# A change to a kernel

A Trainium2 kernel in raw Bass. Each change is traced through the code before it is run; then its result is given, and at the end why.

## The inputs

From the reference program:

~~~python
D_MODEL = 1024
BATCH = 1
SEQ = 256
DEPTH = 2
CHUNK = 64
EPS = 1e-6
ROPE_BASE = 10000.0
RET_HEADS = 4
RET_DIM = 128
RET_VDIM = 128
ATT_HEADS = 8
ATT_DIM = 64
ATT_LEFT_CHUNKS = 8
REL_CLIP = 128
REL_SIZE = CHUNK - 1 + REL_CLIP + 1
SB_HEADS = 16
SB_DIM = 64
SB_BLOCK = 128
N_EXPERTS = 16
N_GROUPS = 4
TOP_K = 2
D_EXPERT = 512
N_EVEN = (DEPTH + 1) // 2
N_ODD = DEPTH // 2
RET_W = RET_HEADS * RET_DIM
RET_VW = RET_HEADS * RET_VDIM
ATT_W = ATT_HEADS * ATT_DIM
EVEN_IN = 2 * RET_W + 2 * RET_VW + 3 * ATT_W
EVEN_MIX = RET_VW + ATT_W
EVEN_SPLITS = (RET_W, 2 * RET_W, 2 * RET_W + RET_VW, 2 * RET_W + 2 * RET_VW,
               2 * RET_W + 2 * RET_VW + ATT_W, 2 * RET_W + 2 * RET_VW + 2 * ATT_W)
SB_W = SB_HEADS * SB_DIM
ODD_IN = 3 * SB_W
HEAD_DIM = 64
ROPE_DIM = HEAD_DIM // 4
ROPE_THETA = 500000.0
Q_BLOCK = 128
FOX_HEADS = D_MODEL // (2 * HEAD_DIM)
NSA_HEADS = D_MODEL // (2 * HEAD_DIM)
NSA_KV_GROUPS = 2
NSA_HPG = NSA_HEADS // NSA_KV_GROUPS
def setup_inputs(seed=0):
    out = dict(first_inputs(seed))
    for name, value in second_inputs(seed + 1).items():
        if name != "x":
            out[name + "_2"] = value
    return out
def setup_inputs(seed=0):
    import zlib
    import numpy as np
    out = dict(_drawn_inputs(seed))
    spreads = {}
    factors = {'att_q_norm_g': 8.0,
     'att_k_norm_g': 3.837,
     'ev_cmp_pos_k_2': 29.431,
     'ev_cmp_pos_v_2': 4.089,
     'od_lambda_2': 8.0,
     'od_subln_g_2': 64.0,
     'att_rel_bias': 3.241}
    for name, (base, spread) in spreads.items():
        noise = np.random.default_rng([zlib.crc32(name.encode()), seed]).standard_normal(out[name].shape)
        drawn = base * np.exp(spread * noise) if base else spread * noise
        out[name] = __import__('jax').numpy.asarray(drawn.astype(out[name].dtype))
    for name, factor in factors.items():
        out[name] = (out[name] * factor).astype(out[name].dtype)
    return out
~~~

## The kernel

This version passes the check below. Parts that the changes do not touch are left out, as marked.

~~~python
import concourse.bass as bass
from concourse import mybir
from contextlib import ExitStack
import numpy as np
F32 = mybir.dt.float32
F32R = mybir.dt.float32r
I32 = mybir.dt.int32
ALU = mybir.AluOpType
ACT = mybir.ActivationFunctionType
AX = mybir.AxisListType
S, D = 256, 1024
TB = S // 128
KD = D // 128
CHUNK = 64
RET_HEADS, RET_DIM = 4, 128
ATT_HEADS = 8
HD = 64
EXPERTS, GROUPS, PER_GROUP, D_EXP = 16, 4, 4, 512
D_FF = 2816
EVEN_IN, ODD_IN, EV_IN, OD_IN = 3584, 3072, 2848, 3072
# ... lines 21 to 26 left out
NEG = -1.0e30
EPS = 1e-6
# ... lines 29 to 35 stand in the diff
EV_ORDER = [3, 4, 5, 0, 1, 2]
class Count:
    def __init__(self, sem, at=0):
        self.sem, self.at, self.n = sem, at, 0
    def up(self):
        self.n += 1
        return self.sem, 1
    def now(self):
        return self.sem, self.at + self.n
class Plan:
    def __init__(self):
        self.tiles, self.chunks, self.turns, self.splits = [], [], {}, []
        self.pe_tiles = self.halves = 0
        self.evac = {"act": 0, "dve": 0}
# ... lines 50 to 52 left out
    def tile(self, user="pe", split=True):
        n = len(self.tiles)
        self.loads[n % RING] += 16
        t = dict(n=n, slot=n % RING, loaded=self.loads[n % RING], user=user, size=TILE)
        if user == "pe":
            t["order"] = self.pe_tiles
            self.pe_tiles += 1
            if split:
                t["split"] = len(self.splits)
                self.splits.append(n)
        else:
            t["order"] = self.others[user]
            self.others[user] += 1
        self.tiles.append(t)
        return n
    def tiles_of(self, count, **kind):
        return [self.tile(**kind) for _ in range(count)]
    def chunk(self, tile, last, evac):
# ... lines 71 to 75 left out
        self.evac[evac] += 1
        self.chunks.append(dict(q=len(self.chunks), tile=tile, ready=ready, evac=evac, done=self.evac[evac]))
# ... lines 78 to 80 left out
        self.n_turns += items
# ... lines 82 to 98 stand in the diff
            group(name, evac, min(512, cols - 512 * j))
    def ada(count):
        for _ in range(count):
            st["ada"].append(p.tiles_of(2, user="ada"))
    def mem():
        st["mem"].append(p.tile(user="mem"))
    def experts(l):
        st[f"moe{l}"] = p.tiles_of(PASSES * PASS_TILES)[0]
    def feed_forward(l):
        st[f"ffn{l}"] = p.tiles_of(3 * FFN_STEPS)[0]
        p.evac["dve"] += 4
    def cross(l):
        t = p.tile()
        st[f"caq{l}"] = (t, [p.chunk(t, i == 1, "act") for i in range(2)])
        t = p.tile()
        st[f"cao{l}"] = (t, [p.chunk(t, i == 3, "dve") for i in range(4)])
    ada(ADA_FIRST)
    for l in range(2):
# ... lines 117 to 132 stand in the diff
    proj("odd_out", D, "dve")
    p.turn("a1h2", KD)
    experts(1)
    for j in EV_ORDER:
        if j == EV_ORDER[-1]:
            st["cmp"] = p.tiles_of(2, split=False)
        group("ev_in", "act", min(512, EV_IN - 512 * j), then=mem if j == EV_ORDER[1] else lambda: None)
# ... lines 140 to 153 left out
def build(nc, a, out):
    plan, st = make_plan()
    tiles, chunks, turns = plan.tiles, plan.chunks, plan.turns
    ctx = ExitStack()
    with ctx:
# ... lines 159 to 175 left out
        GB = sb("row_gains", [128, 3, D])
# ... lines 177 to 180 left out
        CS = sb("constants", [128, a["consts"].shape[1]])
# ... lines 182 to 186 left out
        AG = sb("qk_norm_gains", [128, 3])
# ... lines 188 to 211 left out
        FLAG = sb("overflow_flag", [128, 2], I32)
        FILL = sb("fill", [128, 128], F32R)
        ident, ones = CS[:, 0:128], CS[:, 256:384]
        before = CS[:, 128:256]
        strict = CS[:, 128:512]
        upto = CS[:, 512:640]
        after = CS[:, 640:768]
# ... lines 219 to 235 left out
        ACC = [GB[:, 2, 512 * i:512 * (i + 1)] for i in range(2)]
        SCRF = SCR[:, :, :].rearrange("p a n -> p (a n)")
        PS = ctx.enter_context(nc.psum_tensor("banks", [128, 8, 512], F32))
# ... lines 239 to 252 left out
        ada_used, ada_summed = sem("ada_weights_used"), sem("ada_sums_copied")
        mem_used, mem_taken = sem("mem_weights_used"), sem("mem_keys_values_taken")
        mod_ready = sem("mod_in_psum")
        mod_taken = sem("mod_taken")
# ... lines 257 to 260 left out
        consts_loaded, more_loaded, late_loaded = sem("consts_loaded"), sem("more_loaded"), sem("late_loaded")
# ... lines 262 to 275 left out
        a0_turned, a0_taken = sem("a0_pairs_transposed"), sem("a0_pairs_taken")
        ret_scores, ret_decayed = sem("retention_scores"), sem("retention_decayed")
# ... lines 278 to 286 left out
        scales_ready, gains_loaded, b1_mixed = sem("scales_ready"), sem("gains_loaded"), sem("b1_mixed")
# ... lines 288 to 292 left out
        gates_loaded = sem("gate_biases_loaded")
# ... lines 294 to 329 left out
        def cols(w, lo, n, k0=0, k=KD):
            return w.rearrange("(k p) n -> p k n", p=128)[:, k0:k0 + k, lo:lo + n]
# ... lines 332 to 338 left out
            s = tiles[n]["split"]
# ... lines 340 to 441 left out
        def diff_probs_at(t, i):
            at = (2 * (t % 2) + i) * 384
# ... lines 444 to 450 stand in the diff
            def free(n, i):
                if n >= RING:
# ... lines 453 to 455 left out
                    elif old["user"] == "pe":
                        eng.wait_ge(weights_used, old["order"] + 1)
                    else:
                        eng.wait_ge({"ada": ada_used, "mem": mem_used}[old["user"]], old["order"] + 1)
            def load_half(n, i, src, k):
                width = src.shape[-1]
                dst = half_of(slot(n), i, k * width).rearrange("p (k n) -> p k n", n=width)
                eng.dma_start(dst, src[:, i * k // 2:(i + 1) * k // 2, :]).then_inc(w_loaded[n % RING][i], 16)
            def load(n, src, k):
                for i in range(2):
                    free(n, i)
                    load_half(n, i, src, k)
            def group(ts, w, lo, width=512):
# ... lines 469 to 489 stand in the diff
                loaded_mems[0] += 1
            def stream(name, w, n):
                for j, (ts, _) in enumerate(st[name]):
                    group(ts, w, 512 * j, min(512, n - 512 * j))
            mats = {"g": "exp_w_gate", "u": "exp_w_up", "d": "exp_w_down"}
            def expert_source(l, kind, group, e, half):
                w = a[mats[kind]][l].rearrange("(g e) (k p) n -> g e p k n", e=PER_GROUP, p=128)
                steps = 2 if kind == "d" else 4
                return w[group, e, :, half * steps:(half + 1) * steps, :]
            def expert_slot(ap, kind):
                return ap.rearrange("p (k n) -> p k n", k=2 if kind == "d" else 4)
            def experts(l):
                base = st[f"moe{l}"]
                first_split = tiles[base]["split"]
                for n in range(base - RING, base):
                    if "split" in tiles[n]:
                        eng.wait_ge(split_ready, 2 * tiles[n]["split"] + 2)
                    else:
                        eng.wait_ge({"ada": ada_used, "mem": mem_used}[tiles[n]["user"]], tiles[n]["order"] + 1)
                with eng.Fori(0, PASSES) as g:
                    for i, (kind, e) in enumerate(PASS_ORDER):
                        for half in range(2):
                            n = base + 2 * i + half
                            src = expert_source(l, kind, g, e, half)
# ... lines 514 to 516 left out
            def overflow(l):
                base = st[f"moe{l}"]
                eng.wait_ge(plan_ready, 2 * l + 1)
                over = eng.value_load(FLAG[0:1, 0:1], min_val=0, max_val=1)
                group = eng.value_load(FLAG[0:1, 1:2], min_val=0, max_val=GROUPS - 1)
                with eng.If(over == 1):
                    eng.wait_ge(split_ready, 2 * (tiles[base + PASSES * PASS_TILES + SPLITS - 1]["split"] + 1))
                    for i, (kind, e) in enumerate(PASS_ORDER):
                        for half in range(2):
                            n = 2 * i + half
                            if n >= RING:
                                eng.wait_ge(ovf[l]["used"], n - RING + 1)
                            eng.dma_start(expert_slot(slot(n), kind), expert_source(l, kind, group, e, half))\
                                .then_inc(ovf_loaded[l][n % RING], 16)
                    eng.wait_ge(ovf[l]["used"], PASS_TILES)
            def feed_forward(l):
# ... lines 533 to 540 left out
                first_split = tiles[base]["split"]
                with eng.Fori(0, (FFN_STEPS - 1) // 2) as it:
                    for j in range(6):
                        n = base + 2 + j
                        src, k = source(j % 3, it * 2 + 1 + j // 3)
                        for x in range(2):
                            eng.wait_ge(split_ready, 2 * (first_split + 2 + j - RING) + x + 1 + it * 12)
                            load_half(n, x, src, k)
                load(base + 3 * FFN_STEPS - 1, down[FFN_STEPS - 1], 2)
            def cross(l):
                load(st[f"caq{l}"][0], cols(a["ca_wq_2"][l], 0, 256), KD)
# ... lines 552 to 572 stand in the diff
            mem()
            stream("odd_out", a["odd_w_out"][0], D)
            experts(1)
            for j, (ts, _) in enumerate(st["ev_in"]):
                lo = 512 * EV_ORDER[j]
                width = min(512, EV_IN - lo)
                if j == 5:
                    for i, w in enumerate(("ev_cmp_w1_k_2", "ev_cmp_w1_v_2")):
                        load(st["cmp"][i], a[w][0].rearrange("(k p) n -> p k n", p=128), 16)
# ... lines 582 to 601 left out
        def _(eng):
# ... lines 603 to 610 left out
                eng.wait_ge(split_ready, 2 * (tiles[n]["split"] + 1))
            def products(dst, steps, start=True, stop=True, fresh=None, **kw):
                for i, ((lh, ll), (rh, rl)) in enumerate(steps):
                    if fresh is not None:
                        fresh(i)
                    first, last = start and i == 0, stop and i == len(steps) - 1
# ... lines 617 to 641 left out
            def turns_taken(name):
                first, items = turns[name]
                for e in range(2):
                    eng.wait_ge(turn_taken[e], (first + items) // 2)
            def bank_free(q):
                if q >= 4:
                    eng.wait_ge(copied[chunks[q - 4]["evac"]], chunks[q - 4]["done"])
# ... lines 649 to 684 left out
            def chunk(q, steps, fresh=None):
                bank_free(q)
                finish_chunk(products(B[4 + q % 4][:, 0:steps[0][1][0].shape[-1]], steps, fresh=fresh), q)
            def group(ts, qs, n, fresh, halfway=None):
                for i, t in enumerate(ts):
                    if i and halfway is not None:
                        halfway()
                    split(t)
                    wh, wl = [ap.rearrange("p (k n) -> p k n", k=4) for ap in
                              (high(tiles[t]["split"])[:, 0:4 * n], low(tiles[t]["split"])[:, 0:4 * n])]
                    for tb, q in enumerate(qs):
                        if i == 0:
                            bank_free(q)
                        wait = None if fresh is None or tb else lambda k: fresh(4 * i + k)
                        mm = products(B[4 + q % 4][:, 0:n], [(tokens(4 * i + k, tb), (wh[:, k, :], wl[:, k, :]))
                                                             for k in range(4)], start=i == 0, stop=i == 1, fresh=wait)
                        if i == 1:
                            finish_chunk(mm, q)
                    if i == 0:
                        mm.then_inc(*used.up())
            def project(name, width=lambda j: 512, between=lambda j: None, fresh=None, halfway=lambda j: None):
                for j, (ts, qs) in enumerate(st[name]):
                    group(ts, qs, width(j), None if j else fresh, lambda: halfway(j))
                    between(j)
            def ada_part(j, i, bank):
                t = st["ada"][j][i]
                loaded(t)
                w = slot(t).rearrange("p (k n) -> p k n", k=4)
                for k in range(4):
                    mm = eng.matmul(B[bank][32 * k:32 * (k + 1), :], CF[:, 4 * i + k:4 * i + k + 1].to_broadcast([128, 32]),
                                    w[:, k, :], start=i == 0, stop=i == 1, skip_group_check=True)
                mm.then_inc(ada_used, 1)
            def ada_parts(j, bank):
                for i in range(2):
                    ada_part(j, i, bank)
            def modulate(j, bank, after=0, at=0):
                acc, bank = ACC[j % 2], B[bank]
                eng.wait_ge(ada_summed, j + 1)
                if after:
                    eng.wait_ge(mod_taken, after)
                if (j % 12) // 2 in (2, 5):
                    mm = eng.matmul(bank[:, :], one_in_32.to_broadcast([128, 128]), acc, start=True, stop=True)
                else:
                    for i in range(4):
                        mm = eng.matmul(bank[:, at + i:at + i + 1], acc[:, i * 128:(i + 1) * 128], one_in_32,
                                        start=True, stop=True)
                mm.then_inc(mod_ready, 1)
# ... lines 732 to 751 left out
            def attention(pairs, between=lambda t: None, first=lambda t: None):
                n, u0, o0 = len(pairs.items), pairs.first, pairs.first_out
                nb = len(pairs.out_banks)
                for t in range(n + 2):
                    if t < n:
# ... lines 757 to 760 left out
                        for tb in range(TB):
                            last = len(heads[0]["scores"][tb]) - 1
# ... lines 763 to 949 left out
            def experts(l):
# ... lines 951 to 959 left out
                eng.wait_ge(mod_taken, 16 + 8 * l)
                first_split = tiles[base]["split"]
# ... lines 962 to 972 left out
                with eng.If(over == 1):
# ... lines 974 to 978 left out
                    eng.wait_ge(ovf[l]["y_high"], 1)
# ... lines 980 to 995 stand in the diff
            turn_normed("a0h1")
            P0 = pview(EVEN_IN)
            def turn_a0(x, at):
                if x >= 2:
                    eng.wait_ge(a0_taken, x - 1)
# ... lines 1001 to 1005 left out
            def retention_scores(h):
                b, kT, qT = B[(2, 3, 0, 1)[h]], QK[:, 4 + h, :], QK[:, h, :]
                eng.matmul(b[:, 0:256], kT[:, 0:128], qT, start=True, stop=True)
# ... lines 1009 to 1040 stand in the diff
                        retention_scores(h)
            project("even_in", fresh=by_pair, between=in_even, halfway=within_even)
# ... lines 1043 to 1054 stand in the diff
                        for tb in range(TB):
                            at = S * (k % 2) + 128 * tb
                            block, by = of_normed(k, tb)
                            mm = eng.transpose(B[2 + k // 2][:, at:at + 128], block, by)
                        if k % 2:
# ... lines 1060 to 1075 stand in the diff
            experts(0)
            eng.wait_ge(moe["multiplied"], 2)
            mem_steps(16, 5)
# ... lines 1079 to 1092 stand in the diff
            eng.wait_ge(copied["act"], chunks[st["odd_in"][-1][1][-1]]["done"])
            stay_busy(0, 4)
            turn("a1qk", lambda i, tb: P1[:, tb, i * 128:(i + 1) * 128])
            turns_taken("a1qk")
# ... lines 1097 to 1108 left out
            for t in range(STICKS + 2):
# ... lines 1110 to 1134 left out
                if t in (1, 3, 5, 7):
                    if t > 1:
                        eng.wait_ge(mod_taken, 20 + t // 2)
# ... lines 1138 to 1141 left out
            eng.wait_ge(mod_taken, 24)
# ... lines 1143 to 1243 left out
            def feed_forward(l):
# ... lines 1245 to 1247 left out
                s0, f0 = tiles[base]["split"], FFN_STEPS * l
# ... lines 1249 to 1259 left out
                def down(wait, n, s, first, last):
# ... lines 1261 to 1283 left out
                end = base + 3 * FFN_STEPS - 1
# ... lines 1285 to 1296 left out
            project("od_in", fresh=features_of_x(busy=0), halfway=within_od,
                    between=lambda j: None if j else eng.wait_ge(mem_taken, 4))
# ... lines 1299 to 1310 left out
        def _(eng):
# ... lines 1312 to 1317 left out
            for dst, src in ((CS[:, :], a["consts"]), (GM[:, :, :], a["gains_fm"]), (ABF[:, :, :], a["ada_b_fm"])):
                eng.dma_start(dst, src).then_inc(consts_loaded, 16)
            eng.dma_start(X[:, :, :], a["x"].rearrange("b (t p) d -> p (b t) d", p=128)).then_inc(x_loaded, 16)
            at_split, parts = [0], [0]
            def splits(end):
                while at_split[0] < end:
                    s = at_split[0]
                    at_split[0] += 1
                    t = tiles[plan.splits[s]]
                    for i in range(2):
                        eng.wait_ge(w_loaded[t["slot"]][i], t["loaded"])
                        if s >= SPLITS and i == 0:
                            eng.wait_ge(weights_used, tiles[plan.splits[s - SPLITS]]["order"] + 1)
                        eng.activation(half_of(high(s), i, t["size"]), half_of(slot(t["n"]), i, t["size"]), ACT.Copy)\
                           .then_inc(high_ready, 1)
# ... lines 1333 to 1360 left out
            def take_chunks(qs, dst):
                for i, q in enumerate(qs):
                    c = chunks[q]
                    if c["evac"] == "act":
# ... lines 1365 to 1373 stand in the diff
            sq, warmed = [0], [0]
# ... lines 1375 to 1377 left out
            def square(dst, src, at):
                sq[0] += 1
                eng.activation(dst, src, ACT.Square, accum_out=SS[:, at:at + 1]).then_inc(squares, 1)
            def take_root(src, width, count):
                eng.activation(ROOT[:, 0:width], src[:, 0:width], ACT.Sqrt, scale=1.0 / count, bias=EPS_[:, :])\
# ... lines 1383 to 1436 left out
                    splits(tiles[ts[1]]["split"] + 3)
# ... lines 1438 to 1590 left out
                return HT[:, i, :]
# ... lines 1592 to 1597 stand in the diff
                eng.activation((MK if kind == "k" else MV)[l].rearrange("p a n -> p (a n)"), B[bank][:, :], ACT.Copy)\
# ... lines 1599 to 1608 left out
            eng.wait_ge(consts_loaded, CONSTS)
# ... lines 1610 to 1612 left out
            for tb in range(TB):
# ... lines 1614 to 1620 stand in the diff
            end = tiles[st["even_in"][-1][0][1]]["split"] + 1
            def take_a0(x, gain=1.0):
                eng.wait_ge(a0_turned, x + 1)
                eng.activation(QK[:, 2 * x:2 * x + 2, :].rearrange("p k n -> p (k n)"), B[x % 2][:, :], ACT.Copy, scale=gain)\
# ... lines 1625 to 1631 stand in the diff
                    eng.wait_ge(by_name[chunks[q]["ready"][0]], chunks[q]["ready"][1])
# ... lines 1633 to 1648 left out
            eng.wait_ge(ret_squared, TB * RET_HEADS)
            take_root(VAR, 8, RET_DIM)
            def in_a0(t):
                if t == 1:
                    for i in range(2):
                        features[0] += 2
# ... lines 1655 to 1663 stand in the diff
            take_turned("a0h2", feature, lambda i: (SCL[:, 1, i:i + 1], MOD[:, 0, 24 + i:25 + i]))
            experts(0)
            norm_x(2)
            eng.wait_ge(scales_ready, 3)
            take_turned("a1h1", feature, lambda i: (SCL[:, 2, i:i + 1], MOD[:, 1, i:i + 1]), True)
# ... lines 1669 to 1675 stand in the diff
                if t < STICKS:
# ... lines 1677 to 1696 left out
            eng.wait_ge(scales_ready, 4)
# ... lines 1698 to 1704 left out
            for j, (ts, qs) in enumerate(st["ev_in"]):
                lo = 512 * EV_ORDER[j]
# ... lines 1707 to 1738 left out
                s = tiles[st[f"caq{l}"][0]]["split"]
# ... lines 1740 to 1746 left out
            def feed_forward(l):
                take_features(KD, lambda k: GM[:, 6 + 3 * l, k:k + 1], 4)
                splits(tiles[st[f"caq{l}"][0]]["split"] + 5)
# ... lines 1750 to 1787 left out
                end = tiles[st[f"ffn{l}"] + 3 * FFN_STEPS - 1]["order"] + 1
# ... lines 1789 to 1814 left out
        def _(eng):
# ... lines 1816 to 1829 left out
            def splits(end):
                while at_split[0] < end:
                    s = at_split[0]
                    at_split[0] += 1
                    n = plan.splits[s]
                    for i in range(2):
                        eng.wait_ge(high_ready, 2 * s + i + 1)
                        low_half(s, n, i, tiles[n]["size"])
# ... lines 1838 to 1881 left out
            def project(name, end=len(plan.splits), between=lambda j: None, before=lambda j: None):
                for j, (ts, _) in enumerate(st[name]):
                    before(j)
                    splits(min(end, tiles[ts[1]]["split"] + 3))
                    between(j)
            def add_projected(name, gate, end=len(plan.splits)):
                for j, (ts, qs) in enumerate(st[name]):
                    splits(min(end, tiles[ts[1]]["split"] + 3))
                    for tb, q in enumerate(qs):
# ... lines 1891 to 1893 left out
                        V(tmp, B[4 + q % 4][:, :], GB[:, gate, j * 512:(j + 1) * 512], ALU.mult).then_inc(copied["dve"], 1)
# ... lines 1895 to 1919 left out
            def add_normed(gain, places, done, new=True):
                seen = set()
                for i, (bank, h, tb) in enumerate(places):
# ... lines 1923 to 1927 left out
                    V(NB[:, tb, to], B[bank][:, :], GB[:, gain, to], ALU.mult).then_inc(taken, 1)
# ... lines 1929 to 1955 left out
                splits(tiles[st[name][1][0][1]]["split"] + 3)
# ... lines 1957 to 1967 left out
            def attention(pairs, ahead=(), between=lambda t: None):
                n, u0, o0 = len(pairs.items), pairs.first, pairs.first_out
                for t in range(n + 3):
# ... lines 1971 to 1995 left out
                    if 1 <= t <= n:
# ... lines 1997 to 2000 left out
                        eng.tensor_copy(pairs.turned(t - 1, 1), B[5][:, 0:pairs.width]).then_inc(probs_copied[1], 1)
# ... lines 2002 to 2041 left out
            def copy_ada(j, bank):
                eng.wait_ge(ada_used, 2 * (j + 1))
                eng.tensor_copy(ACC[j % 2], B[bank][:, :]).then_inc(ada_summed, 1)
# ... lines 2045 to 2052 stand in the diff
                if i // 2 in (2, 5):
                    g = GB[:, int(i // 2 == 5), (i % 2) * 512:(i % 2 + 1) * 512]
                    V(g, bank[:, :], g, ALU.add).then_inc(mod_taken, 1)
                else:
                    V(to, bank[:, at:at + 4], ABF[:, l, 4 * i:4 * i + 4], ALU.add).then_inc(mod_taken, 1)
                if i in (3, 9):
                    n = 2 * l + i // 6
                    eng.wait_ge(mod_taken, ada_taken[0])
                    at = 8 + 24 * (i // 6)
                    eng.scalar_tensor_tensor(out=SCL[:, n, :], in0=MOD[:, l, at:at + 8], scalar=1.0, in1=GM[:, n, :],
                                             op0=ALU.add, op1=ALU.mult).then_inc(scales_ready, 1)
# ... lines 2064 to 2237 left out
            def experts(l):
# ... lines 2239 to 2243 left out
                splits(first["split"] + SPLITS)
                route(l)
                take_gathered(5 * l, l, 1)
# ... lines 2247 to 2254 stand in the diff
                        t = tiles[first["n"] + i]
# ... lines 2256 to 2273 left out
            eng.wait_ge(consts_loaded, CONSTS)
            eng.tensor_copy(FILL[:, :], ones).then_inc(fill_ready, 1)
            take_turned("mem0", lambda i: MEM_HT[0][:, i, :], lambda i: (GM[:, 10, i:i + 1], None))
            copy_ada(1, 5)
            ada_take(0, 6)
# ... lines 2279 to 2282 left out
            copy_ada(2, 4)
            ada_take(1, 7)
# ... lines 2285 to 2299 stand in the diff
                    tmp = [NB[:, i // 2, (i % 2) * 512:(i % 2 + 1) * 512].rearrange("p (h n) -> p h n", h=8) for i in range(4)]
# ... lines 2301 to 2312 left out
                if j == 4:
                    root(32)
                    eng.wait_ge(copied["act"], chunks[st["even_in"][3][1][1]]["done"])
                    for tb in range(TB):
                        q = P0[:, tb, 2048:3072].rearrange("p (h n) -> p h n", h=16)
# ... lines 2318 to 2330 stand in the diff
                    eng.wait_ge(copied["act"], chunks[st["even_in"][-1][1][-1]]["done"])
                    for h in range(RET_HEADS):
# ... lines 2333 to 2338 left out
                if t == 1:
                    for i in range(2):
                        parts[0] += 2
# ... lines 2342 to 2354 stand in the diff
            take_turned("a1h1", feature, lambda i: (SCL[:, 2, i:i + 1], MOD[:, 1, i:i + 1]), True)
            def in_odd(j):
                if 2 <= j <= ADA_ODD + 1:
                    ada_take(14 + j, 3)
            eng.tensor_scalar(minus_upto, before, 1.0, None, ALU.subtract).then_inc(*vec.up())
            eng.tensor_scalar(minus_ones, ones, -1.0, None, ALU.mult).then_inc(*vec.up())
            eng.tensor_copy(stick_ident, ident).then_inc(*vec.up())
# ... lines 2362 to 2369 stand in the diff
                    eng.wait_ge(stick_high, t - 2)
# ... lines 2371 to 2376 left out
                if t in (1, 3, 5, 7):
                    copy_ada(20 + t // 2, 7)
# ... lines 2379 to 2431 left out
            def in_ev(j):
# ... lines 2433 to 2442 left out
                if j == 2:
# ... lines 2444 to 2447 left out
                    for tb in range(TB):
                        for i in range(4):
                            at = (2312, 2568)[i // 2] + HD * (i % 2)
                            eng.tensor_copy(KD4[:, tb, i, :].rearrange("p (r n) -> p r n", r=2),
                                            wide(P2[:, tb, at:at + HD].unsqueeze(1), 128, 2, HD)).then_inc(*vec.up())
# ... lines 2453 to 2462 left out
                if j == 4:
                    eng.wait_ge(cmp_pe, 1)
                    for i in range(2):
                        src = B[i][:, 0:256].rearrange("p (g c a) -> p a g c", g=2, a=8)
                        for hi in range(2):
                            dst = XS[i][:, 8 * hi:8 * hi + 8, 0:30].rearrange("p a (g c) -> p a g c", g=2)
                            eng.tensor_copy(dst, src[:, :, :, hi:hi + CMP_N]).then_inc(*vec.up())
# ... lines 2470 to 2495 left out
            def in_b0(t):
                if t == 0:
                    eng.wait_ge(cmp_pe, 4)
                    for g in range(2):
                        V(VB[:, 256 * g:256 * (g + 1)].rearrange("p (n d) -> p n d", n=4),
                          wide(B[6][:, 64 * g:64 * (g + 1)].unsqueeze(1), 128, 4, HD),
                          wide(block_mask[:, 4 * g:4 * g + 4].unsqueeze(2), 128, 4, HD), ALU.mult).then_inc(*vec.up())
# ... lines 2503 to 2540 left out
                s = tiles[st[f"caq{l}"][0]]["split"]
# ... lines 2542 to 2548 left out
                splits(tiles[st[f"caq{l}"][0]]["split"] + 5)
# ... lines 2550 to 2589 left out
            for i in range(2):
                V(SCR[:, i, 0:HD], lp[:, 2 * i, :], lp[:, 2 * i + 1, :], ALU.mult).then_inc(*vec.up())
# ... lines 2592 to 2596 left out
            def in_od(j):
                if j == 1:
# ... lines 2599 to 2603 left out
                    eng.tensor_scalar(AG[:, 2:3], AG[:, 2:3], 1.0 - lam_init, None, ALU.mult).then_inc(*vec.up())
# ... lines 2605 to 2627 left out
            low_parts(KD, lambda k: AG[:, 2:3])
            add_normed_project("od_out", 0)
            cross(1)
# ... lines 2631 to 2642 stand in the diff
            for at in (CHUNK, 256 + CHUNK):
# ... lines 2644 to 2646 left out
            eng.dma_start(GB[:, 0:2, :], a["gate_bias"][2:4].partition_broadcast(128)).then_inc(gates_loaded, 16)
            eng.wait_ge(x_ready, 8)
            for dst, src in ((possel[0:8], a["possel"]), (possel[64:72], a["possel"]),
                             (negsel[0:8], a["negsel"]), (negsel[64:72], a["negsel"])):
                eng.dma_start(dst, src).then_inc(aux_loaded, 16)
# ... lines 2652 to 2720 left out
    at = np.clip(np.arange(S)[:, None] - np.arange(S)[None, :], -(CHUNK - 1), 128) + CHUNK - 1
# ... lines 2722 to 2738 left out
~~~

## The check

Each version is built for the chip and then run in the instruction-level simulator with its race detector on. The run must end, and the outputs must be finite and agree with the reference within bounds. A version can fail by a data race, a semaphore race, a deadlock, NaN or inf, wrong values, a read of memory that it has not written, or a refusal by the build. The simulator fills memory that was never written with NaN and refuses most reads of bytes that still belong to an earlier tile.

## Change 1, to the kernel above

~~~diff
--- before.py
+++ after.py
@@ -29,7 +29,7 @@
 FFN_STEP = 256
 FFN_STEPS = D_FF // FFN_STEP
 PASSES = GROUPS
-ADA_FIRST, ADA_EVEN, ADA_A0, ADA_OUT, ADA_ODD, ADA_A1 = 4, 5, 5, 2, 4, 4
+ADA_FIRST, ADA_EVEN, ADA_A0, ADA_OUT, ADA_ODD, ADA_A1 = 4, 6, 4, 2, 4, 4
 MEM_ORDER = [("k", 0), ("v", 0), ("v", 1), ("k", 1)]
 EVEN_ORDER = [0, 1, 4, 5, 2, 6, 3]
 PASS_TILES = 6 * PER_GROUP
@@ -82,17 +82,13 @@
 def make_plan():
     p = Plan()
     st = {"ada": [], "mem": []}
-    def group(name, evac, width=512, with_ada=False, then=lambda: None):
-        ts, chunk = [], []
+    def group(name, evac, width=512, then=lambda: None):
+        ts = []
         for i in range(2):
             ts.append(p.tile())
             p.tiles[ts[i]]["size"] = 4 * width
             if i == 0:
                 then()
-            if with_ada:
-                chunk.append(p.tile(user="ada"))
-        if with_ada:
-            st["ada"].append(chunk)
         st.setdefault(name, []).append((ts, [p.chunk(ts[1], tb == 1, evac) for tb in range(TB)]))
     def proj(name, cols, evac):
         for j in range(-(-cols // 512)):
@@ -117,16 +113,19 @@
         p.turn(f"mem{l}", KD)
     p.turn("a0h1", KD)
     for j in range(7):
-        group("even_in", "act", with_ada=1 <= j <= ADA_EVEN)
+        ada(1 <= j <= ADA_EVEN)
+        group("even_in", "act")
     ada(ADA_A0)
     for j in range(2):
-        group("even_out", "dve", with_ada=j == 1)
+        ada(j)
+        group("even_out", "dve")
     ada(ADA_OUT - 1)
     p.turn("a0h2", KD)
     experts(0)
     p.turn("a1h1", KD)
     for j in range(6):
-        group("odd_in", "act", with_ada=1 <= j <= ADA_ODD, then=mem if j == 1 else lambda: None)
+        ada(2 <= j <= ADA_ODD + 1)
+        group("odd_in", "act", then=mem if j == 1 else lambda: None)
     p.turn("a1qk", 16)
     ada(ADA_A1)
     mem()
@@ -444,7 +443,7 @@
             return SCRF[:, at:at + 384]
         def diff_turned_at(t):
             return SCRF[:, 1536 + 384 * (t % 2):1920 + 384 * (t % 2)]
-        CONSTS, MORE, LATE = 16 * 3, 16 * 8, 16 * 3
+        CONSTS, MORE, LATE = 16 * 3, 16 * 7, 16 * 3
         block = ctx.enter_context(nc.Block())
         @block.sync
         def _(eng):
@@ -469,21 +468,11 @@
                 for i, n in enumerate(ts):
                     load(n, cols(w, lo, width, 4 * i, 4), 4)
             loaded_chunks, loaded_mems = [0], [0]
-            def ada_source(i):
-                j = loaded_chunks[0]
-                return cols(a["ada_w"][j // 12], 512 * (j % 12), 512, 4 * i, 4)
             def ada(count=1):
                 for _ in range(count):
-                    for i, n in enumerate(st["ada"][loaded_chunks[0]]):
-                        load(n, ada_source(i), 4)
+                    j = loaded_chunks[0]
                     loaded_chunks[0] += 1
-            def group_with_ada(ts, w, lo, between=lambda: None):
-                for i, n in enumerate(ts):
-                    load(n, cols(w, lo, 512, 4 * i, 4), 4)
-                    if i == 0:
-                        between()
-                    load(st["ada"][loaded_chunks[0]][i], ada_source(i), 4)
-                loaded_chunks[0] += 1
+                    group(st["ada"][j], a["ada_w"][j // 12], 512 * (j % 12))
             def mem():
                 kind, l = MEM_ORDER[loaded_mems[0]]
                 load(st["mem"][loaded_mems[0]], cols(a[{"k": "ca_wk_2", "v": "ca_wv_2"}[kind]][l], 0, MEM_W), KD)
@@ -552,21 +541,21 @@
                 load(st[f"cao{l}"][0], cols(a["ca_wo_2"][l], 0, D, 0, 2), 2)
             ada(ADA_FIRST)
             for j in range(7):
-                load_group = group_with_ada if 1 <= j <= ADA_EVEN else group
-                load_group(st["even_in"][j][0], a["even_w_in"][0], 512 * EVEN_ORDER[j])
+                ada(1 <= j <= ADA_EVEN)
+                group(st["even_in"][j][0], a["even_w_in"][0], 512 * EVEN_ORDER[j])
             ada(ADA_A0)
-            group(st["even_out"][0][0], a["even_w_out"][0], 0)
-            group_with_ada(st["even_out"][1][0], a["even_w_out"][0], 512)
+            for j in range(2):
+                ada(j)
+                group(st["even_out"][j][0], a["even_w_out"][0], 512 * j)
             ada(ADA_OUT - 1)
             experts(0)
-            def overflow_and_mem():
-                overflow(0)
-                mem()
             for j in range(6):
+                ada(2 <= j <= ADA_ODD + 1)
                 if j == 1:
-                    group_with_ada(st["odd_in"][j][0], a["odd_w_in"][0], 512 * j, overflow_and_mem)
-                elif j <= ADA_ODD and j:
-                    group_with_ada(st["odd_in"][j][0], a["odd_w_in"][0], 512 * j)
+                    load(st["odd_in"][1][0][0], cols(a["odd_w_in"][0], 512, 512, 0, 4), 4)
+                    overflow(0)
+                    mem()
+                    load(st["odd_in"][1][0][1], cols(a["odd_w_in"][0], 512, 512, 4, 4), 4)
                 else:
                     group(st["odd_in"][j][0], a["odd_w_in"][0], 512 * j)
             ada(ADA_A1)
@@ -980,16 +969,17 @@
                     scatter(ovf[l], 1, [(PASSES, 0)])
                     eng.wait_ge(ovf[l]["added"], 4)
             eng.wait_ge(c_ready, 1)
+            ada_parts(0, 4)
             eng.wait_ge(consts_loaded, CONSTS)
-            ada_parts(0, 4)
             turn_normed("mem0")
             ada_parts(1, 5)
             modulate(0, 6)
             turn("mem1", lambda i, tb: NB[:, tb, i * 128:(i + 1) * 128])
             ada_parts(2, 4)
             modulate(1, 7)
-            ada_parts(3, 5)
+            ada_part(3, 0, 5)
             modulate(2, 6, 1)
+            ada_part(3, 1, 5)
             modulate(3, 7, 2)
             eng.wait_ge(mod_taken, 4)
             eng.wait_ge(fill_ready, 1)
@@ -1009,32 +999,38 @@
                 eng.matmul(b[:, 256:384], kT[:, 128:256], qT[:, 128:256], start=True, stop=True)\
                     .then_inc(ret_scores, 1)
             def retention_values(h):
-                eng.wait_ge(ret_decayed, (3, 4, 4, 4)[h])
+                eng.wait_ge(ret_decayed, (1, 2, 3, 4)[h])
+                if h == 2:
+                    eng.wait_ge(ret_decayed, 4)
                 at = 256 * (h % 2)
                 b, s_, v = B[2 + h // 2], SCR[:, h, :], (lambda jb: P0[:, jb, 1024 + 128 * h:1152 + 128 * h])
                 eng.matmul(b[:, at:at + 128], s_[:, 0:128], v(0), start=True, stop=True)
                 eng.matmul(b[:, at + 128:at + 256], s_[:, 128:256], v(0), start=True, stop=False)
                 eng.matmul(b[:, at + 128:at + 256], s_[:, 256:384], v(1), start=False, stop=True).then_inc(ret_values, 1)
             def in_even(j):
-                if 1 <= j <= ADA_EVEN:
-                    ada_part(3 + j, 1, 2)
+                if j <= ADA_EVEN - 2:
+                    modulate(4 + j, 3, 4 + j)
                 if j == 3:
                     eng.wait_ge(a0_rotated, 1)
                     for x in range(4):
                         turn_a0(x, 256 * x)
                 if j == 5:
                     eng.wait_ge(a0_normed, 1)
+                    eng.wait_ge(ada_summed, 10)
                     for x in range(4):
                         turn_a0(4 + x, 2048 + 256 * x)
-                if j == 6:
-                    eng.wait_ge(mod_taken, 4 + ADA_EVEN)
+                    eng.wait_ge(mod_taken, 9)
+                    eng.wait_ge(a0_taken, 4)
                     for h in range(2):
                         retention_scores(h)
             def within_even(j):
-                if 2 <= j <= ADA_EVEN + 1:
-                    modulate(2 + j, 3, 2 + j)
-                if 1 <= j <= ADA_EVEN:
-                    ada_part(3 + j, 0, 2)
+                if j == 0:
+                    turns_taken("a0h1")
+                if j <= ADA_EVEN - 2:
+                    ada_parts(4 + j, 2)
+                if j == 5:
+                    eng.wait_ge(a0_taken, 4)
+                    ada_parts(9, 0)
                 if j == 6:
                     eng.wait_ge(a0_taken, 8)
                     for h in range(2, RET_HEADS):
@@ -1043,12 +1039,13 @@
             for h in range(RET_HEADS):
                 retention_values(h)
             eng.wait_ge(copied["act"], chunks[st["even_in"][5][1][1]]["done"])
-            ada_parts(9, 6)
+            modulate(9, 7, 9)
+            ada_parts(10, 6)
             def in_a0(t):
-                if t <= 4:
-                    modulate(9 + t, 7, 9 + t)
-                if t < 4:
-                    ada_parts(10 + t, 6)
+                if t <= 3:
+                    modulate(10 + t, 7, 10 + t)
+                if t < 3:
+                    ada_parts(11 + t, 6)
                 if t == 1:
                     eng.wait_ge(a0_mixed, 1)
                     for k in range(RET_HEADS):
@@ -1060,16 +1057,14 @@
                             mm.then_inc(feature_turned, 2)
                     features_wait(RET_HEADS)
             attention(Pairs("a0", P0), in_a0)
+            ada_parts(14, 0)
             eng.wait_ge(mod_taken, 14)
             eng.wait_ge(out_split, PAIR_OUTS["a0"])
             eo = [q for _, qs in st["even_out"] for q in qs]
-            def in_out(j):
-                if j:
-                    ada_part(14, 1, 0)
-            project("even_out", halfway=lambda j: ada_part(14, 0, 0) if j else None, between=in_out)
+            project("even_out", between=lambda j: None if j else modulate(14, 1))
             eng.wait_ge(copied["dve"], chunks[eo[1]]["done"])
             ada_parts(15, 6)
-            modulate(14, 7, at=256)
+            eng.wait_ge(mod_taken, 15)
             turn_normed("a0h2")
             turns_taken("a0h2")
             modulate(15, 7, at=260)
@@ -1079,14 +1074,12 @@
             turn_normed("a1h1", (2, 2, 2, 2))
             def in_odd(j):
                 if 1 <= j <= ADA_ODD:
-                    ada_part(15 + j, 1, 2)
+                    modulate(15 + j, 3, 15 + j)
             def within_odd(j):
                 if j == 0:
                     eng.wait_ge(mem_taken, 1)
-                if 2 <= j <= ADA_ODD + 1:
-                    modulate(14 + j, 3, 14 + j)
                 if 1 <= j <= ADA_ODD:
-                    ada_part(15 + j, 0, 2)
+                    ada_parts(15 + j, 2)
             project("odd_in", fresh=by_pair, between=in_odd, halfway=within_odd)
             eng.wait_ge(mod_taken, 20)
             P1 = pview(ODD_IN)
@@ -1365,9 +1358,12 @@
                         eng.wait_ge(by_name[c["ready"][0]], c["ready"][1])
                         o = dst(i)
                         eng.activation(o, B[4 + q % 4][:, 0:o.shape[-1]], ACT.Copy).then_inc(copied["act"], 1)
-            def take_project(name, dst, end=len(plan.splits), first=lambda j: None, then=lambda j: None):
+            def take_project(name, dst, end=len(plan.splits), first=lambda j: None, then=lambda j: None,
+                             before=lambda j, end: None):
                 for j, (ts, qs) in enumerate(st[name]):
-                    splits(min(end, tiles[ts[1]]["split"] + 3))
+                    last = min(end, tiles[ts[1]]["split"] + 3)
+                    before(j, last)
+                    splits(last)
                     first(j)
                     take_chunks(qs, lambda i: dst(j, i))
                     then(j)
@@ -1592,6 +1588,10 @@
             def copy_ada(j, bank):
                 eng.wait_ge(ada_used, 2 * (j + 1))
                 eng.activation(ACC[j % 2], B[bank][:, :], ACT.Copy).then_inc(ada_summed, 1)
+            def splits_and_ada(end, j, bank):
+                splits(end - 1)
+                copy_ada(j, bank)
+                splits(end)
             def take_mem(m, bank):
                 kind, l = MEM_ORDER[m]
                 eng.wait_ge(mem_used, m + 1)
@@ -1614,7 +1614,7 @@
                 square(PR[:, tb * D:(tb + 1) * D], X[:, tb, :], tb)
             eng.wait_ge(squares, sq[0])
             take_root(SS, TB, D)
-            splits(tiles[st["even_in"][0][0][0]]["split"] + 2)
+            splits(tiles[st["even_in"][0][0][0]]["split"] + 1)
             eng.wait_ge(scales_ready, 1)
             take_turned("a0h1", feature, lambda i: (SCL[:, 0, i:i + 1], MOD[:, 0, i:i + 1]), True)
             P0 = pview(EVEN_IN)
@@ -1625,7 +1625,10 @@
                     .then_inc(a0_taken, 1)
             for j, (ts, qs) in enumerate(st["even_in"]):
                 at = 512 * EVEN_ORDER[j]
-                splits(min(end, tiles[ts[1]]["split"] + 3))
+                last = min(end, tiles[ts[1]]["split"] + 3)
+                if j < ADA_EVEN:
+                    splits_and_ada(last, 4 + j, 0 if j == 5 else 2)
+                splits(last)
                 if j == 4:
                     root(32, HD)
                 for tb, q in enumerate(qs):
@@ -1655,9 +1658,12 @@
                         eng.wait_ge(feature_turned, features[0])
                         eng.activation(HH[:, 2 * i:2 * i + 2, :].rearrange("p k n -> p (k n)"), B[2 + i][:, :], ACT.Copy)\
                             .then_inc(features_high, 2)
+                if t < 3:
+                    copy_ada(11 + t, 6)
+            copy_ada(10, 6)
             attention(Pairs("a0", P0), AHEAD["a0"], in_a0)
+            copy_ada(14, 0)
             take_project("even_out", None, tiles[st["even_out"][-1][0][1]]["split"] + 1)
-            copy_ada(14, 0)
             norm_x(1)
             copy_ada(15, 6)
             eng.wait_ge(scales_ready, 2)
@@ -1669,7 +1675,8 @@
             take_mem(0, 5)
             P1 = pview(ODD_IN)
             take_project("odd_in", lambda j, tb: P1[:, tb, j * 512:(j + 1) * 512],
-                         tiles[st["odd_in"][-1][0][1]]["split"] + 1)
+                         tiles[st["odd_in"][-1][0][1]]["split"] + 1,
+                         before=lambda j, last: splits_and_ada(last, 15 + j, 2) if 1 <= j <= ADA_ODD else None)
             take_turned("a1qk", lambda i: QK[:, i, :], lambda i: (HD ** -0.5, None) if i < 8 else None)
             eng.preload_act_table_set("natural_log_exp_and_others")
             for t in range(STICKS + 3):
@@ -2045,8 +2052,8 @@
             ada_taken = [0]
             def ada_take(j, bank, at=0):
                 l, i = j // 12, j % 12
-                if j == 16:
-                    eng.wait_ge(gates_loaded, 16)
+                if i == 4:
+                    eng.wait_ge(gates_loaded, 16 * (l + 1))
                 eng.wait_ge(mod_ready, j + 1)
                 bank, to = B[bank], MOD[:, l, 4 * i:4 * i + 4]
                 ada_taken[0] += 1
@@ -2247,8 +2254,7 @@
                 low_gathered(5 * l)
                 copy_back(5 * l, 0)
                 if l == 0:
-                    for j in (14, 15):
-                        ada_take(j, 7, 256 + 4 * (j - 14))
+                    ada_take(15, 7, 260)
                 eng.wait_ge(backs_copied, 5 * l + 1)
                 with eng.Fori(0, PASSES) as p:
                     def low_at(i):
@@ -2285,15 +2291,14 @@
             copy_ada(3, 5)
             ada_take(2, 6)
             ada_take(3, 7)
-            splits(tiles[st["even_in"][0][0][0]]["split"] + 2)
+            splits(tiles[st["even_in"][0][0][0]]["split"] + 1)
             eng.wait_ge(scales_ready, 1)
             take_turned("a0h1", feature, lambda i: (SCL[:, 0, i:i + 1], MOD[:, 0, i:i + 1]), True)
-            eng.wait_ge(more_loaded, MORE)
-            eng.tensor_scalar(AG[:, 0:1], AG[:, 0:1], HD ** -0.5, None, ALU.mult).then_inc(*vec.up())
             P0 = pview(EVEN_IN)
             def in_even(j):
-                if 2 <= j <= ADA_EVEN + 1:
-                    ada_take(2 + j, 3)
+                if j == 3:
+                    eng.wait_ge(more_loaded, MORE)
+                    eng.tensor_scalar(AG[:, 0:1], AG[:, 0:1], HD ** -0.5, None, ALU.mult).then_inc(*vec.up())
                 if j == 2:
                     eng.wait_ge(copied["act"], chunks[st["even_in"][1][1][1]]["done"])
                     eng.wait_ge(late_loaded, LATE)
@@ -2318,13 +2323,13 @@
                         ins = V(q, q, wide(RSD[:, 16 * tb:16 * tb + 16].unsqueeze(2), 128, 16, HD), ALU.mult)
                     ins.then_inc(a0_normed, 1)
             project("even_in", tiles[st["even_in"][-1][0][1]]["split"] + 1, in_even,
-                    lambda j: copy_ada(2 + j, 2) if 2 <= j <= ADA_EVEN + 1 else None)
+                    lambda j: ada_take(3 + j, 3) if 1 <= j < ADA_EVEN else None)
             eng.wait_ge(more_loaded, MORE)
-            for i, h in enumerate((2, 3, 0, 1)):
-                eng.wait_ge(ret_scores, i + 1)
+            for h in range(RET_HEADS):
+                eng.wait_ge(ret_scores, h + 1)
                 V(SCR[:, h, :], B[(2, 3, 0, 1)[h]][:, 0:384], SCR[:, h, :], ALU.mult).then_inc(ret_decayed, 1)
             eng.wait_ge(bias_masked, 1)
-            copy_ada(9, 6)
+            ada_take(9, 7)
             def in_a0(t):
                 if t == 0:
                     root(8)
@@ -2342,13 +2347,12 @@
                         eng.wait_ge(features_high, parts[0])
                         hl, hh = [ap[:, 2 * i:2 * i + 2, :].rearrange("p k n -> p (k n)") for ap in (HL, HH)]
                         V(hl, B[2 + i][:, :], hh.bitcast(F32), ALU.subtract).then_inc(features_split, 2)
-                if t < 4:
-                    copy_ada(10 + t, 6)
-                if t <= 4:
-                    ada_take(9 + t, 7)
+                if t <= 3:
+                    ada_take(10 + t, 7)
             attention(Pairs("a0", P0), AHEAD["a0"], in_a0)
             add_projected("even_out", 0, tiles[st["even_out"][-1][0][1]]["split"] + 1)
             norm_x()
+            ada_take(14, 1)
             take_turned("a0h2", feature, lambda i: (SCL[:, 1, i:i + 1], MOD[:, 0, 24 + i:25 + i]))
             experts(0)
             norm_x()
@@ -2362,8 +2366,7 @@
             eng.tensor_scalar(stick_mask, strict, 1.0, 2.0 ** 100, ALU.subtract, ALU.mult).then_inc(*vec.up())
             settle()
             eng.memset(FINI[:, :], 0.0).then_inc(stick_consts, 1)
-            project("odd_in", tiles[st["odd_in"][-1][0][1]]["split"] + 1, in_odd,
-                    lambda j: copy_ada(14 + j, 2) if 2 <= j <= ADA_ODD + 1 else None)
+            project("odd_in", tiles[st["odd_in"][-1][0][1]]["split"] + 1, before=in_odd)
             take_turned("a1qk", lambda i: QK[:, i, :], lambda i: (HD ** -0.5, None) if i < 8 else None)
             for t in range(STICKS + 3):
                 if t >= 3:
@@ -2631,12 +2634,13 @@
             feed_forward(1)
         @block.gpsimd
         def _(eng):
-            for dst, src in ((AG[:, :], a["qk_gains"]), (GB[:, 0:2, :], a["gate_bias"][0:2].partition_broadcast(128)),
+            eng.wait_ge(scales_ready, 1)
+            eng.dma_start(GB[:, 0:2, :], a["gate_bias"][0:2].partition_broadcast(128)).then_inc(gates_loaded, 16)
+            for dst, src in ((AG[:, :], a["qk_gains"]),
                              (RW[:, :, :], cols(a["router_w"], 0, 16)), (RB[:, :], a["router_b"].partition_broadcast(128)),
                              (POS[:, :, :], a["cmp_pos"]), (W2[:, :], a["cmp_w2"]), (PI[:, :], a["positions_fm"]),
                              (FB[:, :], a["fox_bias"].partition_broadcast(128))):
                 eng.dma_start(dst, src).then_inc(more_loaded, 16)
-            eng.wait_ge(scales_ready, 1)
             for dst, src in ((bias, a["rel_bias"]), (EARLY, a["early"]), (SCR[:, 0:RET_HEADS, :], a["decay"])):
                 eng.dma_start(dst, src).then_inc(late_loaded, 16)
             eng.wait_ge(late_loaded, LATE)
~~~

### Trace

**Step 1. Hunks in the diff's order.**
- Constants: `ADA_EVEN` 5→6, `ADA_A0` 5→4.
- Plan: `with_ada` goes; ada tile pairs sit whole before even_in[1..6], even_out[1], odd_in[2..5]. Ring order changes.
- `MORE` becomes 16*7.
- Sync: `ada` loads through `group`; `group_with_ada` goes.
- PE start: `ada_parts(0, 4)` moves above the `consts_loaded` wait; chunk 3 is halved around `modulate(2, 6, 1)`.
- PE even: chunks 4..8 in bank 2, chunk 9 in bank 0, modulates in bank 3; retention heads 0, 1 move to `in_even(5)`; `retention_values` waits change.
- PE a0/out/odd: chunk 10 on in bank 6, 14 in bank 0 with modulate in bank 1, 16..19 in banks 2 and 3.
- ACT: takes over `copy_ada` for 4..19; one split fewer before a0h1.
- DVE: `ada_take` places change, the gate wait becomes `16 * (l + 1)`, the AG scaling moves to `j == 3`.
- Pool: waits for `scales_ready` first; the gate bias counts on `gates_loaded`.

**Step 2. Plan against loads.** Chunk numbers: 0-3; `ada(1 <= j <= 6)` gives 4-9; A0 gives 10-13; `ada(j)` at j=1 gives 14; then 15; j=2..5 gives 16-19; A1 gives 20-23. Sync makes the same calls in the same order. For odd_in[1] the plan has tile 0, mem, tile 1; sync has load, `overflow(0)`, `mem()`, load. They match. `overflow` waits on the split of tile `base + 96 + SPLITS - 1`. Tiles after the experts are o0t0, o0t1, o1t0, mem, and mem has no "split", so SPLITS is at most 3; those places are unchanged.

**Step 3. Start on PE.** Does `ada_parts(0, 4)` need constants? It reads `CF`, behind `c_ready`, and the slot, behind `loaded(t)`. `one_in_32` is read by `modulate`, after the wait. For `ada_part(3, 0, 5)`, bank 5 held chunk 1; `modulate(1, 7)` waited `ada_summed` 2. `copy_ada(2, 4)` wants `ada_used` 6, and 7 are issued before `modulate(2)` waits. No cycle.

**Step 4. Even loop, first trip.** PE does e0t0, `turns_taken("a0h1")`, then `ada_parts(4, 2)`. The turns were issued before the project, and their takers need no later PE work, so e0t1 being split later does not block them. ACT: `splits(last - 1)` reaches e1t0, four tiles after e0t0 in the ring. With SPLITS 3 it needs the split one before e0t0 used, an earlier tile. The copy wants `ada_used` 10, which PE gives. `splits(last)` reaches e1t1 and needs e0t0 used, counted before halfway. PE then runs `modulate(4, 3, 4)`, and DVE takes it in `before(1)`.

**Step 5. ACC and the change of copier.** Can ACT overwrite ACC while PE reads it? `copy_ada(4)` writes ACC[0], read by `modulate(2)`. Its wait, `ada_used` 10, comes from matmuls issued after `modulate(2)` and `(3)`, and the PSUM page states that MATMULs complete in program order. For 6 against 4, `modulate(4)` precedes `ada_parts(6)`; 9 against 7, 10 against 8, 14 against 12 and 16 against 14 follow likewise. The semaphore `ada_summed` passes from DVE to ACT: `modulate(3)` waited for 4 before chunk 4 was multiplied, so increment 5 cannot come early. Back to DVE at chunk 20: `modulate(19)` waited for 20 first.

**Step 6. Middle trips and a0.** In `in_even(3)`, `turn_a0(2)` waits for `a0_taken` 1. ACT at j=4 now sits in `copy_ada(8, 2)`, which needs PE's `within_even(4)`. Are the takes earlier? Their line is left out, but the passing code puts it after the wait for chunk readiness in the loop. At j=4 that wait would already need PE past `in_even(3)`, so takes 0 and 1 stand by the end of j=3. Takes 2 and 3 should be beside them; the line is not printed. If so, `within_even(5)`'s `a0_taken` 4 is met before `copy_ada(9, 0)`. In the same way takes 4 to 7 belong by the end of j=5.

**Step 7. Last trips.** Chunk 9 is in bank 0 after `a0_taken` 4, and `ada_summed` 10 precedes `turn_a0(4)`. Scores 0 and 1 use banks 2 and 3: `modulate(8)` waited `ada_summed` 9 for bank 2, and `mod_taken` 9 covers bank 3, given by DVE `before(5)`. Scores 2 and 3 use banks 0 and 1 after `a0_taken` 8. DVE decays heads 0,1,2,3 in issue order. `retention_values(0)` writes bank 2 after decay 1, head 1 after decay 2, and head 2 writes bank 3 after decay 4. Its operand v is chunk group 4, evacuated by ACT before takes 4 to 7.

**Step 8. Chunk 9 on, attention.** With q 10, 11 for even_in[5], its banks are 6 and 7, so the wait on its copies frees both. At t=0 `modulate(10)` wants `ada_summed` 11 (ACT, before attention) and `mod_taken` 10 (DVE, before attention). At t=1 it wants 12, from ACT's `in_a0(0)`, and `mod_taken` 11. At t=3, 14 and 13 follow. DVE's t=1 features precede `ada_take(11)`; PE does not need that take until t=2.

**Step 9. Chunk 14.** Bank 0 is written before the wait for `out_split`. Is it still being read? Attention's bank lines are left out; bank 5 holds turned probabilities. If bank 0 holds scores, the last turn on PE has waited for probabilities made from them. Outputs in bank 0 would be a danger, but the in_a0 use of banks 2 and 3 until t=1 suggests outputs there. `modulate(14, 1)` in bank 1 is followed by the wait `mod_taken` 15 before turns; DVE's take after `norm_x` needs no PE step beyond even_out.

**Step 10. Odd loop.** `ada_parts(16, 2)` at j=1 comes after o1t1 in the ring, within reach. By then all a1h1 features were consumed. `modulate(16, 3, 16)` wants chunk 15 taken, in `experts(0)`. DVE takes 16..19 in `before(2..5)`; the `mod_taken` 20 wait is met.

**Step 11. Pool loads.** Seven loads remain on `more_loaded`: AG, RW, RB, POS, W2, PI, FB, equal to MORE. DVE's wait moved from before the loop to j=3, so j=2 now runs without it. It waits for LATE, which includes EARLY, bias and decay. Whether its left-out lines read PI or AG is not shown. The gate bias is waited on at chunk 4 (16) and chunk 16 (32), by two increments of 16; the second load overwrites what layer 0 reads, so it must already follow those reads. AG is scaled at j=3, and its reader comes through `a0_normed` at j=4.

**Step 12. Weighing.** No fault appears on the printed lines. What stays open is the place of the takes, the unseen j=2 reads and the attention banks. The riskiest new access is `ada_parts(9, 0)` in the bank of the a0 turns, closed by `eng.wait_ge(a0_taken, 4)` before and `eng.wait_ge(ada_summed, 10)` after. The forecast is a pass.

Verdict before the run: it passes the check (chance of passing: 77 in 100).

### Result

The version passed the check. It also gave the right result on a Trainium2 chip.

## Why change 1 passed

A near version failed with a data race:

~~~text
PsumBankConflict: PSUM bank conflict (core 0): PE WRITE(banks) and the earlier DVE READ(banks) both use PSUM bank 3, partitions 0-31, and nothing orders them: the earlier instruction is DVE instruction #84 and engine PE is only synchronized with DVE instructions through #83.
Prior Instruction I-10883 : DVE TensorTensor wait:S[mod_in_psum]>=9 out=[dt.float32@modulation_set+32:[[96, 128], [1, 4]]] in=[dt.float32@banks_set+1536:[[4096, 128], [1, 4]], dt.float32@ada_bias_features_set+32:[[96, 128], [1, 4]]] op=AluOpType.add  update:S[mod_taken]++1
[cut]
~~~

From that version to this one:

~~~diff
--- before.py
+++ after.py
@@ -1020,4 +1020,5 @@
                     for x in range(4):
                         turn_a0(4 + x, 2048 + 256 * x)
+                    eng.wait_ge(mod_taken, 9)
                     eng.wait_ge(a0_taken, 4)
                     for h in range(2):
~~~

The tightest place is bank 3 in `in_even(5)`. `modulate(8, 3, 8)` writes chunk 8's modulation there, and DVE reads it with `ada_take(8, 3)`, from `ada_take(3 + j, 3)` at j=5. The change moves `retention_scores` of heads 0 and 1 forward to this point, and head 1 uses `B[(2, 3, 0, 1)[h]]`, bank 3.

`modulate(8)` itself only waits for `mod_taken` 8, which covers chunk 7's read. The waits on `ada_summed` 10 and `a0_taken` 4 follow increments by ACT. Only `eng.wait_ge(mod_taken, 9)` puts DVE's ninth read before the scores.

The near version lacks exactly that line. Its message shows the read: a DVE TensorTensor with `S[mod_in_psum]>=9` at `banks_set+1536`, which is 3 × 512, incrementing `mod_taken`, with PE synchronized only through the instruction before. The PE instruction is cut; it is likely head 1's score matmul.

The rule comes from the message and the PSUM page: TensorE's write and VectorE's read of one bank and quadrant must be ordered.

The trace in hindsight. Step 7 decided it: "`mod_taken` 9 covers bank 3, given by DVE `before(5)`" is the line whose absence fails. Step 12 ranked `ada_parts(9, 0)` as riskiest instead; the demonstrated risk was bank 3.

Two false steps. Step 1 says ACT "takes over `copy_ada` for 4..19", but `copy_ada(14, 0)` and `copy_ada(15, 6)` were on ACT already; it takes over 4 to 13 and 16 to 19. Step 4 says that with SPLITS 3 the split of e1t0 needs "the split one before e0t0 used", but the ada tiles before e0t0 get no split, so e0t0 is split 0, e1t0 is split 2, and `if s >= SPLITS and i == 0` gives it no such wait; the conclusion that nothing blocks there stands.

Steps 6, 9 and 11 rested partly on left-out lines: the place of `take_a0`, attention's banks, and the reads at j=2. The pass shows no fault there under the check, and the chip run gave the right result.

To carry over. When matmuls into a reused PSUM bank move earlier, find the bank's last reader and check for a wait that covers that reader's read; the wait made before the last write into the bank covers only the read before it.
